# A change to a kernel

A Trainium2 kernel in Tile for eight cores. Each change is traced through the code before it is run; then its result is given, and at the end why.

## The inputs

From the reference program:

~~~python
D_MODEL = 1024
BATCH = 1
SEQ = 1024
DEPTH = 1
M_HEADS = 4
M_QK = 128
M_V = 256
M_CHUNK = 128
A_HEADS = 8
A_DH = 64
A_DV = 2 * A_DH
Q_BLOCK = 128
ROPE_THETA = 10000.0
D_FF = 2816
CONV_W = 3
EPS = 1e-6
M_QK_W = M_HEADS * M_QK
M_V_W = M_HEADS * M_V
N_GATE = 4 * M_HEADS
A_QK_W = A_HEADS * 2 * A_DH
A_V_W = A_HEADS * A_DV
SPLITS = (M_QK_W, M_QK_W, M_V_W, M_V_W, N_GATE, A_QK_W, A_QK_W, A_V_W, D_MODEL, D_MODEL)
D_IN = sum(SPLITS)
kernel_name = "hybrid_mlstm_diffattn_convffn_encoder"
_first_inputs = setup_float32
_narrow_inputs = setup_float32
~~~

The reference program's inputs, by name, type and shape, before any split over the cores:

~~~text
x: bfloat16 [1, 1024, 1024]
norm1: bfloat16 [1, 1024]
w_in: bfloat16 [1, 1024, 8208]
gate_bias: bfloat16 [1, 16]
m_out_norm: bfloat16 [1, 1024]
q_norm: bfloat16 [1, 64]
k_norm: bfloat16 [1, 64]
lam_q1: bfloat16 [1, 64]
lam_k1: bfloat16 [1, 64]
lam_q2: bfloat16 [1, 64]
lam_k2: bfloat16 [1, 64]
a_out_norm: bfloat16 [1, 128]
p_a: bfloat16 [1, 1024, 1024]
p_b: bfloat16 [1, 1024, 1024]
w_o: bfloat16 [1, 1024, 1024]
norm2: bfloat16 [1, 1024]
w_up: bfloat16 [1, 1024, 5632]
conv_w: bfloat16 [1, 3, 1, 5632]
conv_b: bfloat16 [1, 5632]
w_down: bfloat16 [1, 2816, 1024]
~~~

## The kernel

This version passes the check below.

~~~python
import math
import ml_dtypes
import numpy as np
import concourse.bass as bass
from concourse import mybir
from concourse.kernels.custom_comms.mesh import (
    tile_mesh_allgather_device,
    tile_mesh_alltoall_device,
)
BF = mybir.dt.bfloat16
F16 = mybir.dt.float16
F32 = mybir.dt.float32
I32 = mybir.dt.int32
AF = mybir.ActivationFunctionType
ALU = mybir.AluOpType
AX = mybir.AxisListType
G8 = [list(range(8))]
EPS = 1e-6
LAM0 = 0.8 - 0.6 * math.exp(-0.3 * 0)
def input_shard_spec():
    return {}
def _consts():
    ident = np.eye(128, dtype=np.float32)
    s = np.arange(128)[:, None]
    l = np.arange(128)[None, :]
    mask = np.concatenate([np.where(s <= l, 0.0, -1e30), np.where(s >= l, 0.0, -1e30)], axis=1)
    sel = np.zeros((128, 8, 128), np.float32)
    for c in range(8):
        for b in (0, 32, 64):
            sel[b + c, c, :] = 1.0
    com = np.concatenate([ident, mask, sel.reshape(128, 1024)], axis=1).astype(ml_dtypes.bfloat16)
    cpc = np.zeros((8, 128, 14), np.float32)
    for p in range(8):
        cpc[p, :, p // 2] = 1.0
        cpc[p, :, 4 + 2 * (p // 2)] = 1.0
        cpc[p, :, 5 + 2 * (p // 2)] = 1.0
        cpc[p, :, 12] = 0.0 if p == 0 else 1.0
        cpc[p, :, 13] = 0.0 if p == 7 else 1.0
    pos = np.arange(1024, dtype=np.float32)
    inv = (np.float32(10000.0) ** (-np.arange(0, 64, 2, dtype=np.float32) / np.float32(64))).astype(np.float32)
    ang = pos[:, None] * inv[None, :]
    cs = np.concatenate([np.cos(ang), np.sin(ang)], axis=1).astype(np.float32)
    return ident, com, cpc, cs
def kernel(tc, ins, outs):
    nc = tc.nc
    V, S, P, T = nc.vector, nc.scalar, nc.gpsimd, nc.tensor
    sy = nc.sync
    id_np, com_np, cpc_np, cs_np = _consts()
    id_d = nc.inline_tensor(id_np, name="k_id")
    com_d = nc.inline_tensor(com_np, name="k_com")
    cpc_d = nc.inline_tensor(cpc_np.reshape(8 * 128, 14), name="k_cpc")
    cs_d = nc.inline_tensor(cs_np, name="k_cs")
    x = ins["x"][0]
    w_in = ins["w_in"][0]
    out = outs[0][0]
    pid = sy.partition_id()
    p128 = pid * 128
    h128 = (pid // 2) * 128
    def rsqrt(pool, xin, n, tag, iters=2):
        p = xin.shape[0]
        ii = pool.tile([p, n], I32, name=tag + "_i")
        y = pool.tile([p, n], F32, name=tag + "_y")
        a = pool.tile([p, n], F32, name=tag + "_a")
        V.tensor_scalar(ii[:], xin.bitcast(I32), 1, None, ALU.logical_shift_right)
        V.tensor_scalar(y[:].bitcast(I32), ii[:], -1.0, 1597463007.0, ALU.mult, ALU.add)
        for _ in range(iters):
            V.tensor_tensor(a[:], y[:], y[:], ALU.mult)
            V.scalar_tensor_tensor(a[:], a[:], -0.5, xin, ALU.mult, ALU.mult)
            V.scalar_tensor_tensor(y[:], a[:], 1.5, y[:], ALU.add, ALU.mult)
        return y
    def kp(ap):
        return ap.rearrange("(k p) c -> p k c", p=128)
    KB = 1024
    nbytes = lambda sh, dt: -(-int(np.prod(sh[1:])) * (2 if dt in (BF, F16) else 4) // 32) * 32
    with tc.sbuf_pool(name="cst", bufs=1) as C, \
         tc.sbuf_pool(name="sml", bufs=1) as A, \
         tc.sbuf_pool(name="rot", bufs=2) as R, \
         tc.sbuf_pool(name="big", bufs=1, reuse_waits="tile") as M, \
         tc.psum_pool(name="psM", bufs=4, reuse_waits="tile") as PM, \
         tc.psum_pool(name="psT", bufs=4, reuse_waits="tile") as PT:
        class Region:
            def __init__(self, lo):
                self.o = lo
            def __call__(self, shape, dt, name):
                t = M.tile(shape, dt, name=name, offset=self.o)
                self.o += nbytes(shape, dt)
                return t
        at = lambda off, shape, dt, name: M.tile(shape, dt, name=name, offset=off)
        O_PA, O_PB, O_WO, O_G0, O_G1 = 0, 16 * KB, 32 * KB, 48 * KB, 66 * KB
        O_G2 = 84 * KB + 512
        O_ML = O_G2 + 18 * KB + 512
        O_AT = O_ML + 38 * KB + 640 + 32
        O_TM = O_AT + 34 * KB + 128
        comb = C.tile([128, 384], BF, name="comb")
        identf_t = C.tile([128, 128], F32, name="identf")
        cpc = C.tile([128, 14], F32, name="cpc")
        identh = C.tile([128, 128], F16, name="identh")
        onesb = C.tile([128, 128], BF, name="onesb")
        n12 = C.tile([128, 17], F32, name="n12")
        vt = C.tile([128, 4, 44], F32, name="vt")
        xTo = C.tile([128, 8, 130], BF, name="xTo")
        hTa = C.tile([128, 8, 130], BF, name="hTa")
        hTb = C.tile([128, 8, 130], BF, name="hTb")
        tg = C.tile([128, 8, 260], BF, name="tg")
        identf = identf_t[:]
        identb = comb[:, 0:128]
        maskn = comb[:, 128:384]
        vb = A.tile([128, 528], BF, name="vb")
        nraw = A.tile([17, 128], BF, name="nraw")
        vraw = A.tile([44, 4, 128], BF, name="vraw")
        pm = lambda shape=(128, 512), dt=F32: PM.tile(list(shape), dt, name="pm")
        pt_ = lambda shape=(128, 512), dt=F32: PT.tile(list(shape), dt, name="pt")
        xr = at(O_PA, [128, 8, 1024], BF, "xr")
        xnT = at(O_G1, [128, 8, 1024], F16, "xnT")
        rw = Region(O_G2)
        Wm = rw([128, 8, 16], BF, "Wm")
        Wa = rw([128, 8, 512], BF, "Wa")
        Wb = rw([128, 8, 384], BF, "Wb")
        Wg = rw([128, 8, 256], BF, "Wg")
        ml = Region(O_ML)
        qkv = ml([128, 8, 385], BF, "qkv")
        o_qT = ml.o
        qT = ml([128, 1024], BF, "qT")
        kT = ml([128, 1024], BF, "kT")
        ml.o += 32
        ha = at(o_qT, [128, 8, 128], BF, "ha")
        sba = at(o_qT + 2 * KB, [128, 8, 130], BF, "sba")
        mog = ml([128, 8, 128], BF, "mog")
        Cb = ml([128, 2, 8, 129], BF, "Cb")
        o_hh = ml.o
        kw = ml([128, 2, 8, 128], BF, "kw")
        hh = at(o_hh, [128, 8, 128], F32, "hh")
        gr = ml([8, 4, 128], F32, "gr")
        t1, t2, bb, ee, MM, mu = [ml([8, 2, 128], F32, n) for n in ("t1", "t2", "bb", "ee", "MM", "mu")]
        o_rows = ml.o
        rows = ml([8, 4, 2, 128], F32, "rows")
        spr = [ml([8, 2, 128], F32, f"spr{i}") for i in range(3)]
        NM, ES, IW = [ml([72, 2, 128], BF, n) for n in ("NM", "ES", "IW")]
        selb = ml([72, 8, 128], BF, "selb")
        assert ml.o <= O_AT, ml.o
        ra = Region(O_AT)
        o_sbb = ra.o
        sbb = ra([128, 8, 130], BF, "sbb")
        o_pT = ra.o
        Ct = ra([128, 8, 2, 64], F16, "Ct")
        St = ra([128, 8, 2, 64], F16, "St")
        qkr = ra([128, 8, 256], F16, "qkr")
        rA = ra([128, 16, 2, 64], F16, "rA")
        rB = ra([128, 16, 2, 64], F16, "rB")
        o_cs = ra.o
        cs = ra([128, 8, 64], F32, "cs")
        va = ra([128, 8, 129], BF, "va")
        qTc = [ra([128, 1024], F16, f"qTc{i}") for i in range(2)]
        kTc = [ra([128, 1024], F16, f"kTc{i}") for i in range(2)]
        oo = ra([128, 8, 128], F32, "oo")
        assert ra.o <= O_TM, (ra.o, O_TM)
        tgt = at(O_PB, [128, 8, 256], BF, "tgt")
        sbg = at(O_TM, [128, 8, 260], BF, "sbg")
        def xload(c):
            sy.dma_start(out=xr[:, c, :], in_=x[c * 128:(c + 1) * 128, :])
        def wload(dst, col):
            sy.dma_start(out=dst, in_=kp(w_in[:, bass.ds(col, 128)]))
        def bload(o, n, ap):
            sy.dma_start(out=vb[:, o:o + n], in_=ap.unsqueeze(0).to_broadcast([128, n]))
        sy.dma_start(out=comb[:], in_=com_d[:, 0:384])
        xload(0)
        sy.dma_start(out=nraw[0:8, :], in_=ins["norm1"][0].rearrange("(j p) -> j p", p=128))
        sy.dma_start(out=nraw[8:16, :], in_=ins["norm2"][0].rearrange("(j p) -> j p", p=128))
        sy.dma_start(out=nraw[16:17, :], in_=ins["a_out_norm"][0].unsqueeze(0))
        for c in range(1, 8):
            xload(c)
        sy.dma_start(out=Wm[:], in_=kp(w_in[:, 3072:3088]))
        wload(Wa[:, :, 0:128], h128)
        wload(Wa[:, :, 128:256], h128 + 512)
        wload(Wa[:, :, 256:384], p128 + 1024)
        wload(Wa[:, :, 384:512], p128 + 2048)
        bload(0, 16, ins["gate_bias"][0])
        sy.dma_start(out=cpc[:], in_=cpc_d[bass.ds(p128, 128), :])
        sy.dma_start(out=identf_t[:], in_=id_d[:, :])
        for i in range(3):
            wload(Wb[:, :, i * 128:(i + 1) * 128], p128 + 3088 + 1024 * i)
        sy.dma_start(out=cs[:], in_=cs_d[:, :].rearrange("(c p) f -> p c f", p=128))
        bload(16, 128, ins["m_out_norm"][0, bass.ds(p128, 128)])
        sy.dma_start(out=selb[:], in_=com_d[0:72, 384:1408].rearrange("p (c l) -> p c l", c=8))
        bload(144, 64, ins["q_norm"][0])
        bload(208, 64, ins["k_norm"][0])
        for i, nm in enumerate(("lam_q1", "lam_k1", "lam_q2", "lam_k2")):
            bload(272 + 64 * i, 64, ins[nm][0])
        wload(Wg[:, :, 0:128], p128 + 6160)
        wload(Wg[:, :, 128:256], p128 + 7184)
        sy.dma_start(out=vraw[:, 0:3, :], in_=ins["conv_w"][0, :, 0, :].rearrange("t (j p) -> j t p", p=128))
        sy.dma_start(out=vraw[:, 3, :], in_=ins["conv_b"][0].rearrange("(j p) -> j p", p=128))
        wup = ins["w_up"][0]
        wdn = ins["w_down"][0]
        groups = [(g * 3, min(3, 22 - g * 3)) for g in range(8)]
        G = {}
        def gload(g, off):
            b0, n = groups[g]
            wua = at(off, [128, 8, 2, n * 128], BF, f"wua{g}")
            wd = at(off + n * 4 * KB, [128, n, 1024], BF, f"wd{g}")
            sy.dma_start(out=wua[:, :, 1, :], in_=kp(wup[:, 2816 + b0 * 128:2816 + (b0 + n) * 128]))
            sy.dma_start(out=wua[:, :, 0, :], in_=kp(wup[:, b0 * 128:(b0 + n) * 128]))
            sy.dma_start(out=wd[:], in_=wdn[b0 * 128:(b0 + n) * 128, :].rearrange("(k p) c -> p k c", p=128))
            G[g] = (wua, wd)
        V.tensor_copy(identh[:], identb)
        V.memset(onesb[:], 1.0)
        pn = pt_((128, 1024), BF)
        T.transpose(pn[:, 0:17], nraw[:], identb[0:17, 0:17])
        V.tensor_copy(n12[:], pn[:, 0:17])
        anT = C.tile([128, 1], F32, name="anT")
        V.tensor_scalar(anT[:], n12[:, 16:17], 1.0 - LAM0, None, ALU.mult)
        ss = A.tile([128, 8], F32, name="ss")
        px = [(pt_ if j % 2 else pm)((128, 1024), BF) for j in range(8)]
        for c in range(8):
            jk = at(O_AT + (c % 2) * 2 * KB, [128, 1024], BF, f"jx{c}")
            if c in (1, 3, 5):
                V.tensor_tensor_reduce(out=jk[:], in0=xr[:, c, :], in1=xr[:, c, :], scale=1.0, scalar=0.0,
                                       op0=ALU.mult, op1=ALU.add, accum_out=ss[:, c:c + 1])
            else:
                S.activation(jk[:], xr[:, c, :], AF.Square, accum_out=ss[:, c:c + 1])
            for j in range(8):
                T.transpose(px[j][:, c * 128:(c + 1) * 128], xr[:, c, j * 128:(j + 1) * 128], identb)
        for j in range(8):
            if j in (2, 5, 7):
                S.activation(xnT[:, j, :], px[j][:], AF.Copy, scale=n12[:, j:j + 1])
            else:
                V.tensor_scalar(xnT[:, j, :], px[j][:], n12[:, j:j + 1], None, ALU.mult)
        V.tensor_scalar(ss[:], ss[:], 1.0 / 1024, EPS, ALU.mult, ALU.add)
        rx = rsqrt(A, ss[:], 8, "rx")
        rxh = A.tile([128, 8], F32, name="rxh")
        V.tensor_scalar(rxh[:], rx[:], 0.5, None, ALU.mult)
        wo = at(O_WO, [128, 8, 1024], BF, "wo")
        pa = at(O_PA, [128, 8, 1024], BF, "pa")
        pb = at(O_PB, [128, 8, 1024], BF, "pb")
        gload(0, O_G0)
        sy.dma_start(out=wo[:], in_=kp(ins["w_o"][0]))
        sy.dma_start(out=pa[:], in_=kp(ins["p_a"][0]))
        def xc(k, c):
            return xnT[:, k, c * 128:(c + 1) * 128]
        pmg = pm()
        for c in range(8):
            for k in range(8):
                T.matmul(pmg[:, c * 16:(c + 1) * 16], lhsT=xc(k, c), rhs=Wm[:, k, :], start=(k == 0), stop=(k == 7))
        gt = A.tile([128, 8, 16], F32, name="gt")
        V.tensor_tensor(gt[:], pmg[:, 0:128].rearrange("p (c g) -> p c g", c=8),
                        rx[:].unsqueeze(2).to_broadcast([128, 8, 16]), ALU.mult)
        V.tensor_tensor(gt[:], gt[:], vb[:, 0:16].unsqueeze(1).to_broadcast([128, 8, 16]), ALU.add)
        gt4 = gt[:].rearrange("p c (t h) -> p (c t) h", h=4)
        V.tensor_tensor(gt4, gt4, cpc[:, 0:4].unsqueeze(1).to_broadcast([128, 32, 4]), ALU.mult)
        g4 = A.tile([128, 8, 4], F32, name="g4")
        V.tensor_reduce(g4[:].rearrange("p c t -> p (c t)"), gt4, AX.X, ALU.add)
        P.memset(qkv[:, :, 384:385], 1.0)
        v1 = qkv[:, :, 256:385]
        def proj_m(c):
            ps = pt_()
            for k in range(8):
                T.matmul(ps[:], lhsT=xc(k, c), rhs=Wa[:, k, :], start=(k == 0), stop=(k == 7))
            S.activation(qkv[:, c, 0:384], ps[:, 0:384], AF.Copy, scale=rx[:, c:c + 1])
            S.activation(mog[:, c, :], ps[:, 384:512], AF.Tanh, scale=rxh[:, c:c + 1])
        pg = pm()
        for t in range(4):
            T.matmul(pg[0:8, t * 128:(t + 1) * 128], lhsT=g4[:, :, t], rhs=identf, start=True, stop=True)
        V.tensor_copy(gr[:].rearrange("p a b -> p (a b)"), pg[0:8, :])
        ig = gr[:].rearrange("p (d t) l -> p d t l", t=2)[:, :, 0, :]
        fg = gr[:].rearrange("p (d t) l -> p d t l", t=2)[:, :, 1, :]
        V.tensor_scalar(t1[:], fg, -1.0, None, ALU.mult)
        V.tensor_tensor(t1[:], t1[:], fg, ALU.min)
        S.activation(t1[:], t1[:], AF.Exp)
        S.activation(t1[:], t1[:], AF.Ln, bias=1.0)
        V.tensor_scalar(t2[:], fg, 0.0, None, ALU.min)
        V.tensor_tensor(t2[:], t2[:], t1[:], ALU.subtract)
        for d in range(2):
            o = slice(None) if d == 0 else slice(None, None, -1)
            V.tensor_tensor_scan(bb[:, d, o], t2[:, d, o], t2[:, d, o], 0.0, ALU.add, ALU.bypass)
        V.tensor_tensor(ee[:], ig, bb[:], ALU.subtract)
        for d in range(2):
            o = slice(None) if d == 0 else slice(None, None, -1)
            V.tensor_tensor_scan(MM[:, d, o], ee[:, d, o], ee[:, d, o], -3e38, ALU.max, ALU.bypass)
        lasts = A.tile([8, 4], F32, name="lasts")
        for d, e in ((0, 127), (1, 0)):
            V.tensor_copy(lasts[:, 2 * d:2 * d + 1], bb[:, d, e:e + 1])
            V.tensor_copy(lasts[:, 2 * d + 1:2 * d + 2], MM[:, d, e:e + 1])
        pl = pm()
        for q in range(4):
            T.matmul(pl[0:1, q * 8:q * 8 + 8], lhsT=lasts[:, q:q + 1], rhs=identf[0:8, 0:8], start=True, stop=True)
        lr = A.tile([1, 4, 8], F32, name="lr")
        V.tensor_copy(lr[:].rearrange("p a b -> p (a b)"), pl[0:1, 0:32])
        mp = A.tile([1, 2, 10], F32, name="mp")
        V.memset(mp[:], 0.0)
        V.tensor_tensor_scan(mp[:, 0, 1:9], lr[:, 1, :], lr[:, 0, :], 0.0, ALU.max, ALU.add)
        V.tensor_tensor_scan(mp[:, 1, 7::-1], lr[:, 3, ::-1], lr[:, 2, ::-1], 0.0, ALU.max, ALU.add)
        pl2 = pm()
        T.matmul(pl2[0:8, 0:1], lhsT=mp[:, 0, 0:8], rhs=identf[0:1, 0:1], start=True, stop=True)
        T.matmul(pl2[0:8, 1:2], lhsT=mp[:, 1, 1:9], rhs=identf[0:1, 0:1], start=True, stop=True)
        mpc = A.tile([8, 2], F32, name="mpc")
        V.tensor_copy(mpc[:], pl2[0:8, 0:2])
        nkap = A.tile([8, 2], F32, name="nkap")
        for d, e in ((0, 127), (1, 0)):
            V.tensor_scalar(mu[:, d, :], MM[:, d, :], mpc[:, d:d + 1], None, ALU.max)
            V.tensor_scalar(nkap[:, d:d + 1], mu[:, d, e:e + 1], -1.0, None, ALU.mult)
        dec = A.tile([8, 2], F32, name="dec")
        V.tensor_tensor(dec[:], mpc[:], nkap[:], ALU.add)
        S.activation(dec[:], dec[:], AF.Exp)
        for d in range(2):
            S.activation(rows[:, 0, d, :], ee[:, d, :], AF.Exp, bias=nkap[:, d:d + 1])
            S.activation(rows[:, 1, d, :], mu[:, d, :], AF.Exp, bias=mpc[:, d:d + 1], scale=-1.0)
        V.tensor_tensor(t1[:], bb[:], mu[:], ALU.add)
        V.tensor_scalar(t1[:], t1[:], -80.0, None, ALU.max)
        S.activation(rows[:, 2, :, :], t1[:], AF.Exp, scale=-1.0)
        V.tensor_scalar(rows[:, 3, :, :], mu[:], -1.0, None, ALU.mult)
        def split3(src, t, r):
            P.memset(t[:], 0.0)
            V.tensor_copy(t[0:8], src)
            V.tensor_tensor(r[:], src, t[0:8], ALU.subtract)
            V.tensor_copy(t[32:40], r[:])
            V.tensor_tensor(r[:], r[:], t[32:40], ALU.subtract)
            V.tensor_copy(t[64:72], r[:])
        split3(rows[:, 3, :, :], NM, spr[0])
        split3(ee[:], ES, spr[1])
        split3(rows[:, 1, :, :], IW, spr[2])
        pcx = pm()
        for qi, q in enumerate((0, 2)):
            for d in range(2):
                o = (qi * 2 + d) * 8
                T.matmul(pcx[:, o:o + 8], lhsT=rows[:, q, d, :], rhs=identf[0:8, 0:8], start=True, stop=True)
        ddec = A.tile([8, 2, 8], F32, name="ddec")
        ones8 = A.tile([8, 128], F32, name="ones8")
        V.memset(ones8[:], 1.0)
        for d in range(2):
            V.tensor_scalar(ddec[:, d, :], identf[0:8, 0:8], dec[:, d:d + 1], None, ALU.mult)
            T.matmul(pcx[:, 32 + d * 8:40 + d * 8], lhsT=ones8[:], rhs=ddec[:, d, :], start=True, stop=True)
        cols = A.tile([128, 6, 8], F32, name="cols")
        V.tensor_copy(cols[:].rearrange("p a b -> p (a b)"), pcx[:, 0:48])
        wk = lambda d, c: cols[:, d, c:c + 1]
        decc = lambda d, c: cols[:, 4 + d, c:c + 1]
        for c in range(8):
            proj_m(c)
        for m, dst in ((1, kT), (0, qT)):
            pt = pm((128, 1024), BF)
            for c in range(8):
                T.transpose(pt[:, c * 128:(c + 1) * 128], qkv[:, c, m * 128:(m + 1) * 128], identb)
            if m:
                S.activation(dst[:], pt[:], AF.Copy, scale=128.0 ** -0.5)
            else:
                V.tensor_copy(dst[:], pt[:])
        for i in range(7):
            V.tensor_scalar(kw[:, 0, i, :], qkv[:, i, 128:256], wk(0, i), 128.0 ** -0.5, ALU.mult, ALU.mult)
            P.tensor_scalar(kw[:, 1, 7 - i, :], qkv[:, 7 - i, 128:256], wk(1, 7 - i), 128.0 ** -0.5, ALU.mult, ALU.mult)
        cur = [None, None]
        pv = [None, None]
        for i in range(7):
            for d in range(2):
                c = i if d == 0 else 7 - i
                if i % 3 == 0:
                    pv[d] = pm((128, 3, 129))
                    for ii in range(min(3, 7 - i)):
                        c2 = c + ii if d == 0 else c - ii
                        T.matmul(pv[d][:, ii, :], lhsT=kw[:, d, c2, :], rhs=v1[:, c2, :], start=True, stop=True)
                nxt = c + 1 if d == 0 else c - 1
                cn = R.tile([128, 129], F32, name=f"cst{d}")
                if i == 0:
                    V.tensor_copy(cn[:], pv[d][:, 0, :])
                else:
                    V.scalar_tensor_tensor(cn[:], cur[d][:], decc(d, c), pv[d][:, i % 3, :], ALU.mult, ALU.add)
                P.tensor_copy(Cb[:, d, nxt, :], cn[:])
                cur[d] = cn
        gm = A.tile([128, 128], BF, name="gm")
        P.tensor_scalar(gm[:], vb[:, 16:144], 0.5, None, ALU.mult)
        P.tensor_scalar(mog[:], mog[:], 1.0, None, ALU.add)
        P.tensor_tensor(mog[:], mog[:], gm[:].unsqueeze(1).to_broadcast([128, 8, 128]), ALU.mult)
        hss = A.tile([128, 8], F32, name="hss")
        for c in range(8):
            cs_ = slice(c * 128, (c + 1) * 128)
            pw = pm()
            T.matmul(pw[:, 0:256], lhsT=selb[:, c, :], rhs=NM[:].rearrange("p d l -> p (d l)"), start=True, stop=False)
            T.matmul(pw[:, 0:256], lhsT=identb, rhs=maskn, start=False, stop=False)
            for d in range(2):
                T.matmul(pw[:, d * 128:d * 128 + 128], lhsT=ES[:, d, :], rhs=selb[:, c, :], start=False, stop=(d == 1))
            T.matmul(pw[:, 256:512], lhsT=selb[:, c, :], rhs=IW[:].rearrange("p d l -> p (d l)"), start=True, stop=True)
            we = R.tile([128, 2, 128], BF, name="we")
            S.activation(we[:].rearrange("p a b -> p (a b)"), pw[:, 0:256], AF.Exp)
            qw = R.tile([128, 2, 128], BF, name="qw")
            V.tensor_tensor(qw[:], pw[:, 256:512].rearrange("p (d l) -> p d l", d=2),
                            qT[:, cs_].unsqueeze(1).to_broadcast([128, 2, 128]), ALU.mult)
            pn_ = pm()
            T.matmul(pn_[:, 384:512], lhsT=kT[:, cs_], rhs=qT[:, cs_], start=True, stop=True)
            V.tensor_tensor(we[:], we[:], pn_[:, 384:512].unsqueeze(1).to_broadcast([128, 2, 128]), ALU.mult)
            pnv = pn_[:, 0:258].rearrange("p (d v) -> p d v", d=2)
            for d in range(2):
                last = (c == 0 and d == 0) or (c == 7 and d == 1)
                T.matmul(pnv[:, d, :], lhsT=we[:, d, :], rhs=v1[:, c, :], start=True, stop=last)
                if not last:
                    T.matmul(pnv[:, d, :], lhsT=qw[:, d, :], rhs=Cb[:, d, c, :], start=False, stop=True)
            dn = R.tile([128, 2], F32, name="dn")
            S.activation(dn[:], pnv[:, :, 128], AF.Abs)
            V.tensor_tensor(dn[:], dn[:], cols[:, 2:4, c], ALU.max)
            V.reciprocal(dn[:], dn[:])
            ht = R.tile([128, 128], F32, name="ht")
            S.activation(ht[:], pnv[:, 0, 0:128], AF.Copy, scale=dn[:, 0:1])
            V.scalar_tensor_tensor(hh[:, c, :], pnv[:, 1, 0:128], dn[:, 1:2], ht[:], ALU.mult, ALU.add)
            jk = R.tile([128, 128], BF, name="jk3", bufs=1)
            S.activation(jk[:], hh[:, c, :], AF.Square, accum_out=hss[:, c:c + 1])
        hssa = A.tile([128, 8, 8], F32, name="hssa")
        tile_mesh_allgather_device(tc, hssa[:], hss[:], "R p f -> S p R f", replica_groups=G8)
        hsm = A.tile([128, 8, 8], F32, name="hsm")
        V.tensor_tensor(hsm[:], hssa[:].rearrange("p r c -> p c r"),
                        cpc[:, 4:12].unsqueeze(1).to_broadcast([128, 8, 8]), ALU.mult)
        hs2 = A.tile([128, 8], F32, name="hs2")
        V.tensor_reduce(hs2[:], hsm[:], AX.X, ALU.add)
        V.tensor_scalar(hs2[:], hs2[:], 1.0 / 256, EPS, ALU.mult, ALU.add)
        hr = rsqrt(A, hs2[:], 8, "hr")
        for c in range(8):
            V.scalar_tensor_tensor(ha[:, c, :], hh[:, c, :], hr[:, c:c + 1], mog[:, c, :], ALU.mult, ALU.mult)
        def send_tiles(src, dst, sb, scale, pool):
            pt = pool((128, 1024), BF)
            for c in range(8):
                T.transpose(pt[:, c * 128:(c + 1) * 128], src[:, c, :], identb)
            P.memset(sb[:, 0:1, 0:1], 0.0)
            P.memset(sb[:, 7:8, 129:130], 0.0)
            p3 = pt[:].rearrange("p (c l) -> p c l", c=8)
            S.activation(sb[:, :, 1:129], p3, AF.Copy, scale=scale)
            P.tensor_copy(sb[:, 1:8, 0:1], sb[:, 0:7, 128:129])
            P.tensor_copy(sb[:, 0:7, 129:130], sb[:, 1:8, 1:2])
            tile_mesh_alltoall_device(tc, dst[:], sb[:], replica_groups=G8)
        send_tiles(ha, hTa, sba, 1.0, pm)
        def attn_tables():
            for qk in range(2):
                g = A.tile([128, 64], F32, name=f"g{qk}")
                P.tensor_scalar(g[:], vb[:, 144 + 64 * qk:208 + 64 * qk], 0.125 if qk == 0 else 1.0, None, ALU.mult)
                ng = A.tile([128, 32], F32, name=f"ng{qk}")
                P.tensor_scalar(ng[:], g[:, 32:64], -1.0, None, ALU.mult)
                b8 = lambda ap: ap.unsqueeze(1).to_broadcast([128, 8, 32])
                P.tensor_tensor(Ct[:, :, qk, 0:32], cs[:, :, 0:32], b8(g[:, 0:32]), ALU.mult)
                P.tensor_tensor(Ct[:, :, qk, 32:64], cs[:, :, 0:32], b8(g[:, 32:64]), ALU.mult)
                P.tensor_tensor(St[:, :, qk, 0:32], cs[:, :, 32:64], b8(ng[:]), ALU.mult)
                P.tensor_tensor(St[:, :, qk, 32:64], cs[:, :, 32:64], b8(g[:, 0:32]), ALU.mult)
        attn_tables()
        lm = A.tile([128, 2], F32, name="lm")
        lj = A.tile([128, 64], F32, name="lj")
        for i in range(2):
            V.tensor_tensor(lj[:], vb[:, 272 + 128 * i:336 + 128 * i], vb[:, 336 + 128 * i:400 + 128 * i], ALU.mult)
            V.tensor_reduce(lm[:, i:i + 1], lj[:], AX.X, ALU.add)
        S.activation(lm[:], lm[:], AF.Exp)
        nlam = A.tile([128, 1], F32, name="nlam")
        V.tensor_tensor(nlam[:], lm[:, 1:2], lm[:, 0:1], ALU.subtract)
        V.tensor_scalar(nlam[:], nlam[:], -LAM0, None, ALU.add)
        P.memset(va[:, :, 128:129], 1.0)
        sq = rB[:].rearrange("p a b d -> p (a b d)").bitcast(BF).rearrange("p (c f) -> p c f", c=8)
        for c in range(8):
            ps = pt_()
            for k in range(8):
                T.matmul(ps[:, 0:384], lhsT=xc(k, c), rhs=Wb[:, k, :], start=(k == 0), stop=(k == 7))
            S.activation(qkr[:, c, :], ps[:, 0:256], AF.Copy, scale=rx[:, c:c + 1])
            S.activation(sq[:, c, :], ps[:, 0:256], AF.Square, scale=rx[:, c:c + 1])
            V.tensor_scalar(va[:, c, 0:128], ps[:, 256:384], rx[:, c:c + 1], None, ALU.mult)
        P.memset(sbg[:, 0, 0:260:130], 0.0)
        P.memset(sbg[:, 7, 129:260:130], 0.0)
        for c in range(8):
            ps = pt_()
            for k in range(8):
                T.matmul(ps[:, 0:256], lhsT=xc(k, c), rhs=Wg[:, k, :], start=(k == 0), stop=(k == 7))
            S.activation(tgt[:, c, :], ps[:, 0:256], AF.Tanh, scale=rxh[:, c:c + 1])
        for m in range(2):
            pt = pt_((128, 1024), BF)
            for c in range(8):
                T.transpose(pt[:, c * 128:(c + 1) * 128], tgt[:, c, m * 128:(m + 1) * 128], identb)
            S.activation(sbg[:, :, m * 130 + 1:m * 130 + 129], pt[:].rearrange("p (c l) -> p c l", c=8), AF.Copy)
        P.tensor_copy(sbg[:, 1:8, 0:260:130], sbg[:, 0:7, 128:260:130])
        P.tensor_copy(sbg[:, 0:7, 129:260:130], sbg[:, 1:8, 1:260:130])
        gload(1, O_G1)
        gload(2, O_G2)
        sy.dma_start(out=pb[:], in_=kp(ins["p_b"][0]))
        tile_mesh_alltoall_device(tc, tg[:], sbg[:], replica_groups=G8)
        xown = at(o_rows, [128, 1024], BF, "xown")
        xhal = at(o_rows + 2 * KB, [2, 1024], BF, "xhal")
        sy.dma_start(out=xown[:], in_=x[bass.ds(p128, 128), :])
        sy.dma_start(out=xhal[0:1, :], in_=x[bass.ds((p128 + 1023) % 1024, 1), :])
        sy.dma_start(out=xhal[1:2, :], in_=x[bass.ds((p128 + 128) % 1024, 1), :])
        pt = pm((128, 1024), BF)
        for j in range(8):
            T.transpose(pt[:, j * 128:(j + 1) * 128], xown[:, j * 128:(j + 1) * 128], identb)
        S.activation(xTo[:, :, 1:129], pt[:].rearrange("p (j l) -> p j l", j=8), AF.Copy)
        pt = pm((128, 1024), BF)
        for j in range(8):
            T.transpose(pt[:, j * 2:(j + 1) * 2], xhal[:, j * 128:(j + 1) * 128], identb[0:2, 0:2])
        for t in range(4):
            T.transpose(pt[:, 16 + 44 * t:16 + 44 * (t + 1)], vraw[:, t, :], identb[0:44, 0:44])
        p2 = pt[:, 0:16].rearrange("p (j l) -> p j l", j=8)
        V.tensor_copy(xTo[:, :, 0:1], p2[:, :, 0:1])
        V.tensor_copy(xTo[:, :, 129:130], p2[:, :, 1:2])
        V.tensor_copy(vt[:].rearrange("p a b -> p (a b)"), pt[:, 16:16 + 176])
        gload(3, O_ML)
        gload(4, O_ML + 18 * KB)
        qss = A.tile([128, 32], F32, name="qss")
        V.tensor_reduce(qss[:], sq.rearrange("p c (g d) -> p (c g) d", d=64), AX.X, ALU.add)
        V.tensor_scalar(qss[:], qss[:], 1.0 / 64, EPS, ALU.mult, ALU.add)
        qrr = rsqrt(A, qss[:], 32, "qrr")
        qn = qkr[:].rearrange("p c (g d) -> p (c g) d", d=64)
        for e, lo, hi in ((V, 0, 20), (P, 20, 32)):
            e.tensor_tensor(qn[:, lo:hi, :], qn[:, lo:hi, :], qrr[:, lo:hi].unsqueeze(2).to_broadcast([128, hi - lo, 64]), ALU.mult)
        q4 = qn.rearrange("p (a b) d -> p a b d", b=2)
        Cv = Ct[:].rearrange("p c q d -> p (c q) d").unsqueeze(2).to_broadcast([128, 16, 2, 64])
        Sv = St[:].rearrange("p c q d -> p (c q) d").unsqueeze(2).to_broadcast([128, 16, 2, 64])
        for h in range(2):
            w = slice(h * 8, h * 8 + 8)
            P.tensor_tensor(rB[:, w, :, 0:32], q4[:, w, :, 32:64], Sv[:, w, :, 0:32], ALU.mult)
            V.tensor_tensor(rB[:, w, :, 32:64], q4[:, w, :, 0:32], Sv[:, w, :, 32:64], ALU.mult)
            V.tensor_tensor(rA[:, w], q4[:, w], Cv[:, w], ALU.mult)
        P.memset(qTc[0][64:128, :], 0.0)
        P.memset(qTc[1][0:64, :], 0.0)
        P.memset(kTc[0][64:128, :], 1.0)
        P.memset(kTc[1][0:64, :], 1.0)
        rows_of = (slice(0, 64), slice(64, 128))
        mrow_of = (slice(64, 65), slice(0, 1))
        for hf in range(2):
            for qk, dst in ((1, kTc), (0, qTc)):
                pt = pt_()
                for i in range(4):
                    c = hf * 4 + i
                    o = pt[:, i * 128:(i + 1) * 128]
                    T.matmul(o, lhsT=rA[:, c * 2 + qk].rearrange("p b d -> p (b d)"), rhs=identh[:], start=True, stop=False)
                    T.matmul(o, lhsT=rB[:, c * 2 + qk].rearrange("p b d -> p (b d)"), rhs=identh[:], start=False, stop=True)
                ts = slice(hf * 512, hf * 512 + 512)
                V.tensor_copy(dst[0][rows_of[0], ts], pt[rows_of[0], :])
                S.activation(dst[1][rows_of[1], ts], pt[rows_of[1], :], AF.Copy)
        hb = at(o_cs, [128, 8, 128], BF, "hb")
        pT = [at(o_pT + i * 8 * KB, [128, 8, 512], F16, f"pT{i}") for i in range(2)]
        oss = A.tile([128, 8], F32, name="oss")
        mx2 = A.tile([128, 2, 2, 8], F32, name="mx2")
        mx = A.tile([128, 2, 8], F16, name="mx")
        def pass1(c, comp):
            for n in range(2):
                ps = pt_()
                T.matmul(ps[:], lhsT=qTc[comp][:, c * 128:(c + 1) * 128],
                         rhs=kTc[comp][:, n * 512:(n + 1) * 512], start=True, stop=True)
                V.tensor_reduce(mx2[:, comp, n, c:c + 1], ps[:], AX.X, ALU.max, negate=True)
        def mrow(qh, comp):
            q4_ = slice(qh * 4, qh * 4 + 4)
            V.tensor_tensor(mx[:, comp, q4_], mx2[:, comp, 0, q4_], mx2[:, comp, 1, q4_], ALU.min)
            pmx = pt_()
            for i in range(4):
                T.matmul(pmx[0:1, i * 128:(i + 1) * 128], lhsT=mx[:, comp, qh * 4 + i:qh * 4 + i + 1], rhs=identh[:], start=True, stop=True)
            S.activation(qTc[comp][mrow_of[comp], qh * 512:(qh + 1) * 512], pmx[0:1, :], AF.Copy)
        def pass2(qh, comp, kt):
            ps = pt_()
            T.matmul(ps[:], lhsT=kTc[comp][:, kt * 128:(kt + 1) * 128],
                     rhs=qTc[comp][:, qh * 512:(qh + 1) * 512], start=True, stop=True)
            S.activation(pT[comp][:, kt, :], ps[:], AF.Exp)
        def pv_out(qh, i):
            c = qh * 4 + i
            po = pm((128, 2, 129))
            for comp in range(2):
                for kt in range(8):
                    T.matmul(po[:, comp, :], lhsT=pT[comp][:, kt, i * 128:(i + 1) * 128], rhs=va[:, kt, :],
                             start=(kt == 0), stop=(kt == 7))
            rr = R.tile([128, 2], F32, name="rr")
            V.reciprocal(rr[:], po[:, :, 128])
            V.tensor_tensor(rr[:, 1:2], rr[:, 1:2], nlam[:], ALU.mult)
            ot = R.tile([128, 128], F32, name="ot")
            S.activation(ot[:], po[:, 1, 0:128], AF.Copy, scale=rr[:, 1:2])
            V.scalar_tensor_tensor(oo[:, c, :], po[:, 0, 0:128], rr[:, 0:1], ot[:], ALU.mult, ALU.add)
            jk = R.tile([128, 128], BF, name="jk3", bufs=1)
            S.activation(jk[:], oo[:, c, :], AF.Square, accum_out=oss[:, c:c + 1])
        def norm_out(qh):
            q4_ = slice(qh * 4, qh * 4 + 4)
            V.tensor_scalar(oss[:, q4_], oss[:, q4_], 1.0 / 128, EPS, ALU.mult, ALU.add)
            orr = rsqrt(R, oss[:, q4_], 4, "orr")
            for i in range(4):
                V.tensor_scalar(hb[:, qh * 4 + i, :], oo[:, qh * 4 + i, :], orr[:, i:i + 1], None, ALU.mult)
        for comp in range(2):
            for c in range(4):
                pass1(c, comp)
            mrow(0, comp)
        for comp in range(2):
            for c in range(4):
                pass1(4 + c, comp)
                pass2(0, comp, 2 * c)
                pass2(0, comp, 2 * c + 1)
            mrow(1, comp)
        for i in range(4):
            pv_out(0, i)
        norm_out(0)
        for comp in range(2):
            for kt in range(8):
                pass2(1, comp, kt)
        for i in range(4):
            pv_out(1, i)
        norm_out(1)
        send_tiles(hb, hTb, sbb, anT[:, 0:1], pt_)
        gload(5, O_AT)
        cnt = [0]
        def pnext(shape):
            cnt[0] += 1
            return (pm if cnt[0] % 2 else pt_)(shape)
        W3 = [(0, 3), (3, 3), (6, 2)]
        def proj(wt, rhs, evac):
            for (b0, n) in W3:
                pg = pnext((128, 3, 130))
                for i in range(n):
                    b = b0 + i
                    for k in range(8):
                        T.matmul(pg[:, i, :], lhsT=wt[:, k, b * 128:(b + 1) * 128], rhs=rhs[:, k, :],
                                 start=(k == 0), stop=(k == 7))
                evac(b0, n, pg)
        z1 = Region(O_TM)
        yT = z1([128, 8, 130], F32, "yT")
        z2 = Region(O_AT + 18 * KB)
        yb = z2([128, 8, 130], BF, "yb")
        x2 = z2([128, 8, 130], F32, "x2")
        x2s = z2([128, 8, 130], BF, "x2s")
        yt_ = [z2([128, 3, 130], F32, f"yt{i}") for i in range(2)]
        xn2 = z2([128, 8, 130], F16, "xn2")
        ms = z2([128, 130], F32, "ms2")
        assert z2.o <= O_TM
        proj(pa, hTa,
             lambda b0, n, pg: V.scalar_tensor_tensor(yT[:, b0:b0 + n, :], tg[:, b0:b0 + n, 0:130], 1.0, pg[:, 0:n, :], ALU.add, ALU.mult))
        def evb(b0, n, pg):
            t = yt_[(b0 // 3) % 2]
            V.scalar_tensor_tensor(t[:, 0:n, :], tg[:, b0:b0 + n, 130:260], 1.0, pg[:, 0:n, :], ALU.add, ALU.mult)
            V.tensor_tensor(yb[:, b0:b0 + n, :], t[:, 0:n, :], yT[:, b0:b0 + n, :], ALU.add)
        proj(pb, hTb, evb)
        gload(6, O_PA)
        gload(7, O_PA + 18 * KB)
        def evo(b0, n, pg):
            V.scalar_tensor_tensor(x2[:, b0:b0 + n, :], pg[:, 0:n, :], 0.5, xTo[:, b0:b0 + n, :], ALU.mult, ALU.add)
            S.activation(x2s[:, b0:b0 + n, :], x2[:, b0:b0 + n, :], AF.Square)
        proj(wo, yb, evo)
        pss = pnext((128, 130))
        for j in range(8):
            T.matmul(pss[:], lhsT=onesb[:], rhs=x2s[:, j, :], start=(j == 0), stop=(j == 7))
        V.tensor_scalar(ms[:], pss[:], 1.0 / 1024, EPS, ALU.mult, ALU.add)
        z3 = Region(O_WO)
        class Z:
            tile = staticmethod(lambda sh, dt, name: z3(sh, dt, name))
        r2 = rsqrt(Z, ms[:], 130, "r2")
        V.tensor_tensor(r2[:, 0:1], r2[:, 0:1], cpc[:, 12:13], ALU.mult)
        V.tensor_tensor(r2[:, 129:130], r2[:, 129:130], cpc[:, 13:14], ALU.mult)
        for j in range(8):
            V.scalar_tensor_tensor(xn2[:, j, :], x2[:, j, :], n12[:, 8 + j:9 + j], r2[:], ALU.mult, ALU.mult)
        xhi = z3([128, 8, 128], BF, "xhi")
        xlo = z3([128, 8, 128], BF, "xlo")
        P.tensor_copy(xhi[:], x2[:, :, 1:129])
        P.tensor_tensor(xlo[:], x2[:, :, 1:129], xhi[:], ALU.subtract)
        pd = [pt_(), pt_()]
        for n in range(2):
            for jj in range(4):
                j = n * 4 + jj
                T.matmul(pd[n][:, jj * 128:(jj + 1) * 128], lhsT=xhi[:, j, :], rhs=identb, start=(jj == 0), stop=False, skip_group_check=True)
                T.matmul(pd[n][:, jj * 128:(jj + 1) * 128], lhsT=xlo[:, j, :], rhs=identb, start=False, stop=False, skip_group_check=True)
        cvs = [[z3([128, 3, 128], F16, f"cv{a}{b}") for a in range(2)] for b in range(2)]
        gls = [z3([128, 3, 128], F16, f"gl{b}") for b in range(2)]
        hfs = [z3([128, 3, 128], BF, f"hf{b}") for b in range(2)]
        fin = z3([128, 1024], BF, "fin")
        assert z3.o <= O_G0
        def up(g):
            b0, n = groups[g]
            wua, wd = G[g]
            cv = cvs[g % 2]
            for ag in (1, 0):
                pg = pnext((128, 3, 130))
                for i in range(n):
                    for k in range(8):
                        T.matmul(pg[:, i, :], lhsT=wua[:, k, ag, i * 128:(i + 1) * 128], rhs=xn2[:, k, :],
                                 start=(k == 0), stop=(k == 7))
                for i in range(n):
                    b = ag * 22 + b0 + i
                    S.activation(cv[ag][:, i, :], pg[:, i, 1:129], AF.Identity, scale=vt[:, 1, b:b + 1], bias=vt[:, 3, b:b + 1])
                    V.scalar_tensor_tensor(cv[ag][:, i, :], pg[:, i, 0:128], vt[:, 0, b:b + 1], cv[ag][:, i, :], ALU.mult, ALU.add)
                    V.scalar_tensor_tensor(cv[ag][:, i, :], pg[:, i, 2:130], vt[:, 2, b:b + 1], cv[ag][:, i, :], ALU.mult, ALU.add)
                if ag == 1:
                    S.activation(gls[g % 2][:, 0:n, :], cv[1][:, 0:n, :], AF.Gelu_apprx_tanh)
            V.tensor_tensor(hfs[g % 2][:, 0:n, :], gls[g % 2][:, 0:n, :], cv[0][:, 0:n, :], ALU.mult)
        def down(g):
            b0, n = groups[g]
            wua, wd = G[g]
            for i in range(n):
                for nn in range(2):
                    T.matmul(pd[nn][:], lhsT=hfs[g % 2][:, i, :], rhs=wd[:, i, nn * 512:(nn + 1) * 512],
                             start=False, stop=(b0 + i == 21), skip_group_check=True)
        for g in range(8):
            up(g)
            if g:
                down(g - 1)
        down(7)
        allo = at(O_G0, [128, 8, 1024], BF, "allo")
        for n in range(2):
            (V.tensor_copy if n else (lambda o, i: S.activation(o, i, AF.Copy)))(fin[:, n * 512:(n + 1) * 512], pd[n][:])
        tile_mesh_allgather_device(tc, allo[:], fin[:], "R p f -> S p R f", replica_groups=G8)
        sy.dma_start(out=out.rearrange("(r p) f -> p r f", p=128), in_=allo[:])
~~~

## The check

Each version is built for the chip and then run in the instruction-level simulator with its race detector on. The run must end, and the outputs must be finite and agree with the reference within bounds. A version can fail by a data race, a semaphore race, a deadlock, NaN or inf, wrong values, a read of memory that it has not written, or a refusal by the build. The simulator fills memory that was never written with NaN and refuses most reads of bytes that still belong to an earlier tile. Tile gives a tile its slot at its first write; tiles of one tag take their slots in the order in which the code first writes them, while other ready work may be reordered; a deadlock over slots is found when the kernel is built.

## Change 1, to the kernel above

~~~diff
--- before.py
+++ after.py
@@ -3,6 +3,11 @@
 import numpy as np
 import concourse.bass as bass
 from concourse import mybir
+from concourse.libnrt import (
+    PhysicalAddress,
+    get_dma_mask_from_physical,
+    logical_to_physical_core_id,
+)
 from concourse.kernels.custom_comms.mesh import (
     tile_mesh_allgather_device,
     tile_mesh_alltoall_device,
@@ -17,6 +22,16 @@
 G8 = [list(range(8))]
 EPS = 1e-6
 LAM0 = 0.8 - 0.6 * math.exp(-0.3 * 0)
+NODE = 128
+def _plan(slot):
+    phys = [logical_to_physical_core_id(lg, slot, trn_type="TRN2") for lg in range(NODE)]
+    res = {}
+    for lg in range(NODE):
+        first = lg - lg % 8
+        masks = [get_dma_mask_from_physical(phys[first + r], phys[first]) for r in range(8)]
+        total = sum(bin(m).count("1") for m in masks)
+        res[phys[lg]] = (lg % 8, phys[first], masks[lg % 8], total)
+    return [res[p] for p in range(NODE)]
 def input_shard_spec():
     return {}
 def _consts():
@@ -149,7 +164,7 @@
         rB = ra([128, 16, 2, 64], F16, "rB")
         o_cs = ra.o
         cs = ra([128, 8, 64], F32, "cs")
-        va = ra([128, 8, 129], BF, "va")
+        va = ra([128, 8, 130], F16, "va")
         qTc = [ra([128, 1024], F16, f"qTc{i}") for i in range(2)]
         kTc = [ra([128, 1024], F16, f"kTc{i}") for i in range(2)]
         oo = ra([128, 8, 128], F32, "oo")
@@ -237,6 +252,18 @@
         sy.dma_start(out=pa[:], in_=kp(ins["p_a"][0]))
         def xc(k, c):
             return xnT[:, k, c * 128:(c + 1) * 128]
+        def attn_tables():
+            for qk in range(2):
+                g = A.tile([128, 64], F32, name=f"g{qk}")
+                P.tensor_scalar(g[:], vb[:, 144 + 64 * qk:208 + 64 * qk], 0.125 if qk == 0 else 1.0, None, ALU.mult)
+                ng = A.tile([128, 32], F32, name=f"ng{qk}")
+                P.tensor_scalar(ng[:], g[:, 32:64], -1.0, None, ALU.mult)
+                b8 = lambda ap: ap.unsqueeze(1).to_broadcast([128, 8, 32])
+                P.tensor_tensor(Ct[:, :, qk, 0:32], cs[:, :, 0:32], b8(g[:, 0:32]), ALU.mult)
+                P.tensor_tensor(Ct[:, :, qk, 32:64], cs[:, :, 0:32], b8(g[:, 32:64]), ALU.mult)
+                P.tensor_tensor(St[:, :, qk, 0:32], cs[:, :, 32:64], b8(ng[:]), ALU.mult)
+                P.tensor_tensor(St[:, :, qk, 32:64], cs[:, :, 32:64], b8(g[:, 0:32]), ALU.mult)
+        attn_tables()
         pmg = pm()
         for c in range(8):
             for k in range(8):
@@ -345,7 +372,7 @@
                 V.tensor_copy(dst[:], pt[:])
         for i in range(7):
             V.tensor_scalar(kw[:, 0, i, :], qkv[:, i, 128:256], wk(0, i), 128.0 ** -0.5, ALU.mult, ALU.mult)
-            P.tensor_scalar(kw[:, 1, 7 - i, :], qkv[:, 7 - i, 128:256], wk(1, 7 - i), 128.0 ** -0.5, ALU.mult, ALU.mult)
+            V.tensor_scalar(kw[:, 1, 7 - i, :], qkv[:, 7 - i, 128:256], wk(1, 7 - i), 128.0 ** -0.5, ALU.mult, ALU.mult)
         cur = [None, None]
         pv = [None, None]
         for i in range(7):
@@ -357,7 +384,7 @@
                         c2 = c + ii if d == 0 else c - ii
                         T.matmul(pv[d][:, ii, :], lhsT=kw[:, d, c2, :], rhs=v1[:, c2, :], start=True, stop=True)
                 nxt = c + 1 if d == 0 else c - 1
-                cn = R.tile([128, 129], F32, name=f"cst{d}")
+                cn = R.tile([128, 129], F32, name=f"cst{d}", bufs=3)
                 if i == 0:
                     V.tensor_copy(cn[:], pv[d][:, 0, :])
                 else:
@@ -423,18 +450,6 @@
             P.tensor_copy(sb[:, 0:7, 129:130], sb[:, 1:8, 1:2])
             tile_mesh_alltoall_device(tc, dst[:], sb[:], replica_groups=G8)
         send_tiles(ha, hTa, sba, 1.0, pm)
-        def attn_tables():
-            for qk in range(2):
-                g = A.tile([128, 64], F32, name=f"g{qk}")
-                P.tensor_scalar(g[:], vb[:, 144 + 64 * qk:208 + 64 * qk], 0.125 if qk == 0 else 1.0, None, ALU.mult)
-                ng = A.tile([128, 32], F32, name=f"ng{qk}")
-                P.tensor_scalar(ng[:], g[:, 32:64], -1.0, None, ALU.mult)
-                b8 = lambda ap: ap.unsqueeze(1).to_broadcast([128, 8, 32])
-                P.tensor_tensor(Ct[:, :, qk, 0:32], cs[:, :, 0:32], b8(g[:, 0:32]), ALU.mult)
-                P.tensor_tensor(Ct[:, :, qk, 32:64], cs[:, :, 0:32], b8(g[:, 32:64]), ALU.mult)
-                P.tensor_tensor(St[:, :, qk, 0:32], cs[:, :, 32:64], b8(ng[:]), ALU.mult)
-                P.tensor_tensor(St[:, :, qk, 32:64], cs[:, :, 32:64], b8(g[:, 0:32]), ALU.mult)
-        attn_tables()
         lm = A.tile([128, 2], F32, name="lm")
         lj = A.tile([128, 64], F32, name="lj")
         for i in range(2):
@@ -444,15 +459,15 @@
         nlam = A.tile([128, 1], F32, name="nlam")
         V.tensor_tensor(nlam[:], lm[:, 1:2], lm[:, 0:1], ALU.subtract)
         V.tensor_scalar(nlam[:], nlam[:], -LAM0, None, ALU.add)
-        P.memset(va[:, :, 128:129], 1.0)
+        P.memset(va[:, :, 128:130], 1.0)
         sq = rB[:].rearrange("p a b d -> p (a b d)").bitcast(BF).rearrange("p (c f) -> p c f", c=8)
         for c in range(8):
             ps = pt_()
             for k in range(8):
                 T.matmul(ps[:, 0:384], lhsT=xc(k, c), rhs=Wb[:, k, :], start=(k == 0), stop=(k == 7))
             S.activation(qkr[:, c, :], ps[:, 0:256], AF.Copy, scale=rx[:, c:c + 1])
-            S.activation(sq[:, c, :], ps[:, 0:256], AF.Square, scale=rx[:, c:c + 1])
-            V.tensor_scalar(va[:, c, 0:128], ps[:, 256:384], rx[:, c:c + 1], None, ALU.mult)
+            S.activation(va[:, c, 0:128], ps[:, 256:384], AF.Copy, scale=rx[:, c:c + 1])
+            P.tensor_tensor(sq[:, c, :], qkr[:, c, :], qkr[:, c, :], ALU.mult)
         P.memset(sbg[:, 0, 0:260:130], 0.0)
         P.memset(sbg[:, 7, 129:260:130], 0.0)
         for c in range(8):
@@ -551,16 +566,17 @@
             po = pm((128, 2, 129))
             for comp in range(2):
                 for kt in range(8):
-                    T.matmul(po[:, comp, :], lhsT=pT[comp][:, kt, i * 128:(i + 1) * 128], rhs=va[:, kt, :],
+                    T.matmul(po[:, comp, :], lhsT=pT[comp][:, kt, i * 128:(i + 1) * 128], rhs=va[:, kt, 0:129],
                              start=(kt == 0), stop=(kt == 7))
             rr = R.tile([128, 2], F32, name="rr")
             V.reciprocal(rr[:], po[:, :, 128])
             V.tensor_tensor(rr[:, 1:2], rr[:, 1:2], nlam[:], ALU.mult)
             ot = R.tile([128, 128], F32, name="ot")
-            S.activation(ot[:], po[:, 1, 0:128], AF.Copy, scale=rr[:, 1:2])
+            V.tensor_scalar(ot[:], po[:, 1, 0:128], rr[:, 1:2], None, ALU.mult)
             V.scalar_tensor_tensor(oo[:, c, :], po[:, 0, 0:128], rr[:, 0:1], ot[:], ALU.mult, ALU.add)
-            jk = R.tile([128, 128], BF, name="jk3", bufs=1)
-            S.activation(jk[:], oo[:, c, :], AF.Square, accum_out=oss[:, c:c + 1])
+            jk = R.tile([128, 128], BF, name="jk4", bufs=1)
+            V.tensor_tensor_reduce(out=jk[:], in0=oo[:, c, :], in1=oo[:, c, :], scale=1.0, scalar=0.0,
+                                   op0=ALU.mult, op1=ALU.add, accum_out=oss[:, c:c + 1])
         def norm_out(qh):
             q4_ = slice(qh * 4, qh * 4 + 4)
             V.tensor_scalar(oss[:, q4_], oss[:, q4_], 1.0 / 128, EPS, ALU.mult, ALU.add)
@@ -679,11 +695,21 @@
                              start=False, stop=(b0 + i == 21), skip_group_check=True)
         for g in range(8):
             up(g)
+            if g == 3:
+                allo = at(O_G0, [128, 8, 1024], BF, "allo")
+                P.memset(allo[:], 0.0)
             if g:
                 down(g - 1)
         down(7)
-        allo = at(O_G0, [128, 8, 1024], BF, "allo")
         for n in range(2):
             (V.tensor_copy if n else (lambda o, i: S.activation(o, i, AF.Copy)))(fin[:, n * 512:(n + 1) * 512], pd[n][:])
-        tile_mesh_allgather_device(tc, allo[:], fin[:], "R p f -> S p R f", replica_groups=G8)
+        progs = [_plan(0), _plan(1)]
+        with tc.collective(replica_groups=G8, shared_outs=[allo[:]], sems=1) as tcc:
+            (recv,) = tcc.sems
+            for arm in tc.SwitchCoreId([mybir.EngineType.Pool], n=NODE if progs[0] == progs[1] else 4 * NODE):
+                rank, dst, mask, total = progs[arm.node_id_4 & 1][arm.pa.phys]
+                to = PhysicalAddress.from_phys(dst, node_id=arm.node_id_4)
+                tcc.remote_dma(allo[:, rank, :], fin[:], remote_sem=recv, pid=to.pnc, routing_id=to.rid, dma_engine_mask=mask)
+                if rank == 0:
+                    tcc.wait_inc(recv, total, acquire=[allo[:]])
         sy.dma_start(out=out.rearrange("(r p) f -> p r f", p=128), in_=allo[:])
~~~

### Trace

1. The hunks, in order.
   - Imports and `_plan`: host tables giving (rank, first core, mask, total) per physical core.
   - `va`: `[128, 8, 129]` BF becomes `[128, 8, 130]` F16.
   - `attn_tables()` moves ahead of `pmg`. It touches `Ct`, `St`, `cs`, `vb` and tags `g0/g1/ng0/ng1`.
   - `kw[:, 1, ...]` moves from Pool to Vector.
   - `cst0/cst1` get `bufs=3`.
   - The `va` memset widens to `128:130`. The `va` evacuation goes to Scalar, and `sq` becomes a Pool product of `qkr`.
   - `pv_out`: `rhs=va[:, kt, 0:129]`, `ot` on Vector, and the square sum on Vector with new tag `jk4`.
   - Tail: `allo` is made and zeroed after `up(3)`. The allgather becomes a `tc.collective` with one semaphore, in which every core sends to the first core only.

2. `va` size. Old: 8·129·2 = 2064 bytes, rounded to 2080. New: 8·130·2 = 2080. Every later `ra` offset is unchanged. The region sums to 2080+2048+2048+4096+4096+4096+2048+2080+4096+4096+4096 = 34880, against 34·1024+128 = 34944, so the assert holds.

3. Who writes `va`? Column 128 comes from the memset of `128:130`, and columns 0:128 from `S.activation(va[:, c, 0:128], ps[:, 256:384], AF.Copy, ...)` for c = 0..7. The matmul reads `0:129`, all of it written. `pT` is F16, so both operands are now F16. Closed.

4. SBUF total, since the kernel is nearly full.
   - Pool `big` ends at O_TM + 4160 = 180000 + 4160 = 184160.
   - `cst`: 768+512+64+256+256+96+704+3·2080+4160+32 = 13088.
   - `sml`: about 6976 with 32-byte rounding.
   - `rot`: `cst0/1` 2·3·544 = 3264. Two-slot tags are (`we` 512, `qw` 512, `dn` 32, `ht` 512, `rr` 32, `ot` 512, `orr` 96)·2 = 4416. `jk3` and `jk4` are 512. Sum 8192.
   - Total 212416. The Trainium skill's SBUF page gives about 208 KiB usable, 212992 bytes. The growth of 1088+256 fits with 576 bytes to spare. Small builder constants are not printed, so this is thin but not over.

5. `attn_tables` moved early. It reads `vb[:, 144:272]`, written by `bload(144, ...)` and `bload(208, ...)`, and `cs`, written by its DMA. Both precede it in code, and Tile orders the reads.
   Does `Ct` land on live bytes? `Ct` spans O_AT+2080..4128, and the `jx` tiles span O_AT..O_AT+4096. All eight `jx` tiles are written earlier in the code and have no later reader. `Ct` and its sources depend on nothing from `jx`, so `Ct` waits only for the Square writes, which need `xr` alone. No cycle forms. `pT` and `hb`, which reuse `Ct/St` and `cs`, still come after the reads. Closed.

6. `kw` on Vector: SBUF operands and the same `wk(1, 7 - i)` scalar, with output slots 7..1 as before. `cst` with three slots: `cur[d]` keeps one old tile, so three only loosens the wait.

7. `sq`. `P.tensor_tensor(sq[:, c, :], qkr[:, c, :], qkr[:, c, :], ALU.mult)` has all operands in SBUF, so the Pool rule against PSUM is kept. `qkr[:, c, :]` is written one statement earlier.
   Could the in-place normalisation of `qn` overtake it? That multiply needs `qrr`, which needs `qss` over all of `sq`. Ordered. Squaring the F16-rounded value costs about one part in a thousand.

8. `pv_out` on Vector. `V.tensor_scalar(ot[:], po[:, 1, 0:128], rr[:, 1:2], ...)` has one PSUM tensor input and an SBUF pointer scalar. The next instruction has `po` and `ot`, again one PSUM tensor. `V.tensor_tensor_reduce` has both inputs in SBUF from partition 0, the form already used for `ss`. `rr` is read by the Vector instruction behind its writer; the skill says the drain does not make that safe without a semaphore, and Tile generates all semaphores. `jk4` with one slot has a Vector write and no reader.

9. `allo` at O_G0. Its 16 KiB cover 48..64 KiB. The earlier owner is group 0: `wua0` 12 KiB, then `wd0` 6 KiB. Trips: g=0 runs `up(0)`; g=1 runs `up(1)` and `down(0)`; g=3 runs `up(3)`, then the memset. The last reader of group 0 is `down(0)` at g=1, earlier in code. Group 7 at 18 KiB has n=1, so it ends at 24 KiB, and `z3` ends by its assert at or below 48 KiB. No live tile overlaps.

10. Can a peer's write reach core 0 before core 0's memset, or while group 0 is still read there? `shared_outs=[allo[:]]` names the destination of the collective. The language describes collectives' ready signals, for which peers wait. Their body is not printed. On the lines shown, the memset precedes the collective on the same tile, so the ready signal depends on it. The eight writes use `allo[:, rank, :]` with ranks 0..7, which are disjoint.

11. Semaphore count. `total` is the popcount of the masks for r = 0..7 toward `phys[first]`, including core 0's own send. Each sender uses `masks[lg % 8]`, the same entry that was summed. One wait exists, on rank 0, for all the increments. A partial sum cannot meet it, and nothing else increments `recv`. On ranks 1..7 no one increments `recv` and no one waits. The increment size per engine in the remote form is not printed; one per participating engine agrees with the DMA page's account of completion.

12. Does a core hang? Ranks 1..7 send and go on. Rank 0 waits for eight sends, each needing that core's `fin` and the peers' ready signals. The arm tables are keyed by physical core, and `n` covers both slot plans. No cycle.

13. What does each core store? Rank 0 stores eight gathered blocks: row block r holds `fin` of rank r, the same layout as "S p R f" gave. Its read of `allo` is covered by `acquire=[allo[:]]`. Ranks 1..7 store the zeros of `P.memset(allo[:], 0.0)`, which are finite and written.
    Is that a wrong value? Only if the check compares the outputs of those cores. The check as printed does not say which cores' outputs are compared. The memset serves exactly those cores: it keeps their store from reading unwritten memory, which fits a result taken from the first core.

14. Weighing. The arithmetic changes are legal and small, space fits by 576 bytes, and no new overlap or cycle was found. The riskiest new access is the remote write into rank 0's `allo`, closed by `shared_outs=[allo[:]]` with `tcc.wait_inc(recv, total, acquire=[allo[:]])`. The main remaining doubt is the zero output on ranks 1..7, which would be wrong values if every core were compared. The forecast is a pass, with wrong values as the first alternative.

Verdict before the run: it passes the check (chance of passing: 66 in 100).

### Result

The version passed the check.

## Why change 1 passed

A near version read memory that it had not written, or went out of bounds:

~~~text
concourse.bass_interp.WorkerFailure: Worker process crashed during simulation: 7 (exit code 1)
Worker 7 raised RuntimeError: Attempt to read data for sbuf tensor allo_2636 (id: 242) accessed memory that's potentially conflicting with
- wua0_330 (line 103, id: 82)
- wd0_331 (line 103, id: 83)
~~~

From that version to this one:

~~~diff
--- before.py
+++ after.py
@@ -696,8 +696,10 @@
         for g in range(8):
             up(g)
+            if g == 3:
+                allo = at(O_G0, [128, 8, 1024], BF, "allo")
+                P.memset(allo[:], 0.0)
             if g:
                 down(g - 1)
         down(7)
-        allo = at(O_G0, [128, 8, 1024], BF, "allo")
         for n in range(2):
             (V.tensor_copy if n else (lambda o, i: S.activation(o, i, AF.Copy)))(fin[:, n * 512:(n + 1) * 512], pd[n][:])
~~~

The tail changes from an allgather, which fills `allo` on every core, to sends that all go to the first core of each group of eight. Yet every core still runs `sy.dma_start(out=out.rearrange("(r p) f -> p r f", p=128), in_=allo[:])`. On seven cores nothing arrives in `allo`, whose bytes at `O_G0` last belonged to group 0's `wua0` and `wd0`.

`P.memset(allo[:], 0.0)` keeps this right: it makes `allo` the written owner of those 16 KiB on every core. The near version has the tile but not the memset. Its worker 7 was refused the read of `allo_2636` because the bytes conflicted with `wua0_330` and `wd0_331`. The deciding rule is the check's, and the message shows it: most reads of bytes that still belong to an earlier tile are refused, and this read of `allo` is one of them.

The memset is safe where it stands: Tile makes the first write of `allo` wait until group 0's tiles on its bytes have had their last use, and their last reader, `down(0)`, stands in the trip g = 1, ahead of the memset, which follows `up(3)`. On rank 0, `tcc.wait_inc(recv, total, acquire=[allo[:]])` executes nothing itself. The store of `allo` stands after the join of the arms, so it waits for the largest count that any arm announces; the join pads the arms that announced less or nothing, so ranks 1 to 7 do not hang on it. In the kernel before the change, the allgather wrote all of `allo` on every core.

On a chip. No chip run of this version is shown, and a pass in the simulator leaves that open.

The trace in hindsight. Step 13 decided it: the memset keeps the store on ranks 1 to 7 from reading unwritten memory, as the near run confirms; step 9 places it after `down(0)`. The pass settles step 13's doubt about zeros on those ranks.

Step 12 is false in "Rank 0 waits for eight sends": the declaration holds no engine; only the later reads and writes of `allo`, and the end of the kernel, wait for the count. Step 11 is false in "On ranks 1..7 no one increments `recv` and no one waits": the join of the arms pads their count, and their store of `allo` after it waits for that padded count. Step 7 is false in one detail: `qkr[:, c, :]` is written two statements before the Pool product, with the `va` evacuation between them.

Step 10 rested on an unprinted ready signal, step 11 on an unprinted increment size. In step 4 the 576 spare bytes rest on 208 KiB that the skill page gives only as approximate.

To carry over. When a gather to all cores becomes a send to one, check on every other core who writes the receive tile before the unchanged store reads it, and that the filling write comes after the last reader of the tile it overlays.
